# A change to a kernel

A Trainium2 kernel in raw Bass. Each change is traced through the code before it is run; then its result is given, and at the end why.

## The inputs

From the reference program:

~~~python
D_MODEL = 1024
BATCH = 1
SEQ = 256
DEPTH = 2
HEAD_DIM = 64
POOL_WIDTH = D_MODEL // 4
POOL_WINDOWS = (2, 4, 8, 16)
N_POOL_GROUPS = len(POOL_WINDOWS)
POOL_GC = POOL_WIDTH // N_POOL_GROUPS
ATTN_WIDTH = D_MODEL - POOL_WIDTH
N_ATTN_HEADS = ATTN_WIDTH // HEAD_DIM
DIL_PATTERNS = ((128, 1), (512, 4), (2048, 16))
HEADS_PER_PATTERN = N_ATTN_HEADS // len(DIL_PATTERNS)
ROT_DIM = HEAD_DIM // 4
ROPE_THETA = 500000.0
BLK = 128
D_FF = 4 * D_MODEL
PLE_DIM = 256
EPS = 1e-6
DEPTH_2 = 1
GRID_W = 64
CTX_LEN = 256
DN_HEADS = 4
DN_DK = 128
DN_DV = 128
DN_KEY = DN_HEADS * DN_DK
DN_VAL = DN_HEADS * DN_DV
DN_CONV = 3
CHUNK = 64
SC_WIDTH = 512
SC_CONV = 3
FN_GROUPS = 4
FN_GROUP_DIM = 128
FN_WIDTH = FN_GROUPS * FN_GROUP_DIM
N_BRANCH = 3
D_FF_2 = ((8 * D_MODEL // 3 + 255) // 256) * 256
IN_SIZES = (2 * DN_KEY + DN_VAL, DN_VAL, 4 * DN_HEADS, 3 * SC_WIDTH, FN_WIDTH)
N_IN = 2 * DN_KEY + DN_VAL + DN_VAL + 4 * DN_HEADS + 3 * SC_WIDTH + FN_WIDTH
def setup_inputs(seed=0):
    out = dict(first_inputs(seed))
    for name, value in second_inputs(seed + 1).items():
        if name != "x":
            out[name + "_2"] = value
    return out
def setup_inputs(seed=0):
    import zlib
    import numpy as np
    out = dict(_drawn_inputs(seed))
    spreads = {}
    factors = {'norm1': 4.89,
     'pool_scale': 5.317,
     'norm3': 200.0,
     'ctx_2': 34.408,
     'c_ctx_2': 52.512,
     'norm1_g_2': 6.743,
     'dn_onorm_g_2': 178.795,
     'b_gate_2': 8.0,
     'norm2_g_2': 64.0,
     'final_g_2': 28.112,
     'norm2': 7.203,
     'dn_a_log_2': 3.393,
     'dn_dt_bias_2': 3.375,
     'w_fn_out_2': 3.956}
    for name, (base, spread) in spreads.items():
        noise = np.random.default_rng([zlib.crc32(name.encode()), seed]).standard_normal(out[name].shape)
        drawn = base * np.exp(spread * noise) if base else spread * noise
        out[name] = jnp.asarray(drawn.astype(out[name].dtype))
    for name, factor in factors.items():
        out[name] = (out[name] * factor).astype(out[name].dtype)
    return out
~~~

## The kernel

This version passes the check below. Parts that the changes do not touch are left out, as marked.

~~~python
from contextlib import ExitStack
import numpy as np
import concourse.bass as bass
from concourse import mybir
F32 = mybir.dt.float32
F32R = mybir.dt.float32r
I32 = mybir.dt.int32
ALU = mybir.AluOpType
ACT = mybir.ActivationFunctionType
AX = mybir.AxisListType
P = 128
T = 256
# ... lines 13 to 15 left out
DEPTH = 2
# ... lines 17 to 114 left out
LAYER_VECS = (("norm1", KT), ("norm2", KT), ("norm3", KT), ("pool_scale", 2))
# ... lines 116 to 129 left out
Q2, K2, V2, Z2, BA2, SB2, SC2, SX2, FN2 = 0, 512, 1024, 1536, 2048, 2064, 2576, 3088, 3600
# ... lines 131 to 138 left out
class Banks:
    def __init__(self, full, free):
        self.full, self.free = full, free
# ... lines 142 to 144 left out
    def claim(self, pe, name, bank):
        assert name not in self.uses, name
        if self.n_use[bank] > 0:
            pe.wait_ge(self.free[bank], self.n_use[bank])
        self.uses[name] = bank
        self.fulls[name] = self.n_full[bank] + 1
        self.n_use[bank] += 1
        return bank
    def filled(self, mm, bank):
        self.n_full[bank] += 1
        mm.then_inc(self.full[bank], 1)
    def bank(self, name):
        return self.uses[name]
    def wait_full(self, eng, name, nth=0):
        eng.wait_ge(self.full[self.uses[name]], self.fulls[name] + nth)
        return self.uses[name]
def ring(order):
    n = [0]
    def take():
        n[0] += 1
        return order[(n[0] - 1) % len(order)]
    return take
# ... lines 167 to 231 left out
def two_blocks(nc, a, out):
    K, NK = const_columns()
    V, ROWS_A, NV = vec_columns()
    with ExitStack() as ctx:
# ... lines 236 to 238 left out
        def S(name):
            if name not in sems:
                sems[name] = ctx.enter_context(nc.semaphore(name))
            return sems[name]
        kt = sb("consts_sb", [P, NK])
        vec = sb("vec_cols", [P, NV])
# ... lines 245 to 256 left out
        rope_c = sb("rope_cos", [P, T])
        rope_s = sb("rope_sin", [P, T])
# ... lines 259 to 262 left out
        dn_rows = sb("dn_rows", [P, 16])
        neg_a = sb("neg_exp_a", [P, 8])
        mod_cond = sb("silu_c_cols", [P, KT, 32])
        w_ba = sb("w_ba", [P, KT, 16])
# ... lines 267 to 271 left out
        ps = [ctx.enter_context(nc.psum_tensor(f"bank{b}", [P, 512], F32)) for b in range(8)]
        all_hi, all_lo = ([x[:, k, :] for k in range(KT)] for x in (xhi, xlo))
        in_hi = [yhi[:, k, :] for k in range(4)] + all_hi[4:]
        in_lo = [ylo[:, k, :] for k in range(4)] + all_lo[4:]
# ... lines 276 to 293 left out
        ident, ones = col("ident", 0, P), col("ones", 0, P)
# ... lines 295 to 317 left out
        banks = Banks([S(f"bank_full{b}") for b in range(8)], [S(f"bank_free{b}") for b in range(8)])
        block = ctx.enter_context(nc.Block())
        def k_all(w, c, n=256):
            return w[:, c:c + n].rearrange("(k p) n -> p k n", p=P)
        def k_rows(w, r, c=0, n=D):
            return w[r:r + 256, c:c + n].rearrange("(k p) n -> p k n", p=P)
        w_in2 = a["w_in_2"][0]
# ... lines 325 to 374 left out
        for layer in range(DEPTH):
# ... lines 376 to 378 left out
        def chunk(layer, s):
            if s < LAYER_CHUNKS:
                return layer, s
            return (layer + 1, s - LAYER_CHUNKS) if layer + 1 < DEPTH else ("post", s - LAYER_CHUNKS)
        def split_hi(act, name, halves=(0, 1)):
            n = st.width(name)
            for half in halves:
                slot = st.piece(name, half)
                if half == 0:
                    act.wait_ge(landed[st.slot(name)], st.loads(name))
                v = st.pieces(name, half) - PIECES
                if v > 0:
                    act.wait_ge(pieces_done, v)
                nc.scalar.activation(whi[:, slot, 0:n], raw[:, st.slot(name), n * half:n * (half + 1)],
                                     ACT.Copy).then_inc(hi_ready, 1)
        def split_lo(dve, name, halves=(0, 1)):
            n = st.width(name)
            for half in halves:
                slot = st.piece(name, half)
                dve.wait_ge(hi_ready, st.pieces(name, half))
                nc.vector.tensor_tensor(wlo[:, slot, 0:n], raw[:, st.slot(name), n * half:n * (half + 1)],
                                        whi[:, slot, 0:n].bitcast(F32), ALU.subtract).then_inc(lo_ready, 1)
        def ln_exp_tables():
            nc.scalar.preload_act_table_set("natural_log_exp_and_others")
# ... lines 403 to 478 left out
        def pair(b):
            return ps[b][:, :].rearrange("p (m t) -> p m t", m=2)
# ... lines 481 to 716 left out
        def act_delta(act, part, d_, fill):
# ... lines 718 to 733 left out
            for i in range(4 if lat else 2):
# ... lines 735 to 739 left out
                if lat and i < 2:
                    nc.scalar.activation(rs, rs, ACT.Exp, scale=-0.5, bias=lnq_col).then_inc(
                        S("dn_rs"), 1)
                else:
                    nc.scalar.activation(rs, rs, ACT.Exp, scale=-0.5).then_inc(S("dn_rs"), 1)
# ... lines 745 to 758 left out
            for i, g in enumerate(BY_CHUNK):
                if lat:
                    b = W(f"grow{g}")
                    nc.scalar.activation(g_q[:, g, :], ps[b][:, :], ACT.Exp).then_inc(S("lat_egrow"), 1)
                act.wait_ge(*told("dl", i + 1))
                el = scr[1 + i % 2]
                nc.scalar.activation(el, el, ACT.Exp, scale=-1.0).then_inc(S("dn_el"), 1)
                if lat:
                    act.wait_ge(S("lat_du"), i + 1)
                    nc.scalar.activation(g_dec[:, g, :], g_dec[:, g, :], ACT.Exp).then_inc(S("lat_eu"), 1)
                fill(f"T{i}")
            fill("P")
            for n in range(TT):
                nc.scalar.activation(d_.rest(g_X, n), per_pair(ident), ACT.Copy).then_inc(S("dn_XI"), 1)
# ... lines 773 to 1034 left out
        update = relu + relu2
# ... lines 1036 to 1041 left out
        pos_f = early(T)[0:1, :]
        dn_row = early(16)[0:1, :]
# ... lines 1044 to 1054 left out
        first_tables = K["mask"][0]
# ... lines 1056 to 1069 left out
        def _(pe):
            full = banks.filled
            tr = lambda o, x: nc.tensor.transpose(o, x, ident)
            def mod_columns(j):
# ... lines 1074 to 1078 left out
                full(mm, b)
            def mod_chunk(i, take):
                j, r = i // 2, i % 2
                if r == 0:
                    banks.claim(pe, f"mod{j}", take())
                b = banks.bank(f"mod{j}")
                name = ("mod", i)
                if i == 0:
                    pe.wait_ge(S("small_tables"), 1)
# ... lines 1088 to 1093 left out
            def ctx_beta_alpha(take):
                pe.wait_ge(S("w_ba_landed"), 16)
                b = banks.claim(pe, "ctx_ba", take())
                for t in range(TT):
                    for k in range(KT):
                        mm = nc.tensor.matmul(ps[b][:, 16 * t:16 * t + 16], hc[:, k, P * t:P * (t + 1)], w_ba[:, k, :],
                                              start=k == 0, stop=k == KT - 1)
                full(mm, b)
            def features_first(pair_names, src, arrived):
                for c in range(4):
                    arrived(c)
                    b = pair_names(c)
                    for i in range(2):
                        for t in range(TT):
                            at = P * (2 * c + i)
                            mm = tr(ps[b][:, T * i + P * t:T * i + P * (t + 1)], src[:, t, at:at + P])
# ... lines 1110 to 1129 stand in the diff
                def ssq(use, n, b):
                    wait("ssq_in", n, 3)
                    if n != 2:
                        mm = nc.tensor.matmul(ps[b][:, 0:T], ones, red, start=True, stop=True)
                    if n != 3:
                        for t in range(TT):
                            mm = nc.tensor.matmul(ps[b][:, T + 2 * t:T + 2 * t + 2], red[:, P * t:P * (t + 1)],
                                                  ones[:, 0:2], start=True, stop=True)
                    full(mm, b)
                def rotate(s):
                    wait("z_raw", s + 1, 6)
                    b = CL(f"rot{s}")
                    full(nc.tensor.matmul(ps[b][:, :], col("rot", 0, P),
                                          z_raw[s % 2].rearrange("p m t -> p (m t)"), start=True, stop=True), b)
                def scores(n):
                    for hd in HEADS[4 * n:4 * n + 4]:
# ... lines 1146 to 1150 left out
                        full(nc.tensor.matmul(ps[b][:, P:P + T], qh[:, P:T], kh, start=True, stop=True), b)
                for s in range(6):
                    b = C(f"qk{s}")
                    project(pe, (layer, s), lambda m: (b, T * m), KT, in_hi, in_lo,
                            (lambda f: wait("n1_act", f + 1, KT)) if s == 0 else None)
                    if s == 0:
# ... lines 1157 to 1161 left out
                        full(mm, b)
# ... lines 1163 to 1177 left out
                project(pe, (layer, 8), lambda m: (b, T * m), KT, in_hi, in_lo)
                scores(2)
                for kind, x in ATT[layer]:
                    if kind == "T":
# ... lines 1182 to 1187 left out
                        full(tr(ps[b][:, 2 * P:3 * P], e[:, 2 * P:3 * P]), b)
                    elif kind == "V":
# ... lines 1190 to 1202 left out
                        full(mm, b)
# ... lines 1204 to 1206 left out
                    elif kind == "pool":
# ... lines 1208 to 1212 left out
                        full(mm, b)
                    elif kind == "mod":
                        mod_chunk(x, high)
                    elif kind == "modc":
                        mod_columns(x)
                    elif kind == "ctx":
                        if x == 0:
                            pe.wait_ge(S("hc_ready"), 4)
                        project_whole(pe, ("ctx", x), banks.claim(pe, f"ctx_c{x}", high()), hc)
                    elif kind == "ba":
                        ctx_beta_alpha(low)
                todo = list(range(10, 46))
                def step():
# ... lines 1226 to 1238 left out
                    else:
                        if j == 0:
                            for b in range(4):
                                banks.claim(pe, (layer, f"down{b}"), b)
# ... lines 1243 to 1269 left out
            take = ring(range(8))
            C = lambda use: banks.claim(pe, use, take())
            def sum_tiles(b, src, signal, before, per):
                for k in range(KT):
                    if k % per == 0:
                        pe.wait_ge(S(signal), before + k // per + 1)
                    mm = nc.tensor.matmul(ps[b][:, 0:T], ones, src[:, k, :], start=k == 0, stop=k == KT - 1)
                full(mm, b)
            b = C("norm1")
            for k in range(KT):
# ... lines 1280 to 1284 left out
                mm = nc.tensor.matmul(ps[b][:, 0:T], ones, pre_x[:, k, :], start=k == 0, stop=k == KT - 1)
            full(mm, b)
# ... lines 1287 to 1294 left out
            pe_lat_inputs(pe, take)
            pe_delta(pe, "lat", D_LAT, take, filler("lat", lat_fill))
            l = n_tiles + len(LAT_FILL)
            for g in range(4):
                pe.wait_ge(S("fn_u"), g // 2 + 1)
                for t in range(TT):
                    b = C(f"fch{g}{t}")
                    full(nc.tensor.matmul(ps[b][:, 0:T], fn_u[g // 2][:, g % 2, P * t:P * (t + 1)], col("dft_ch", 0, T),
                                          start=True, stop=True), b)
            for i in range(2):
                pe.wait_ge(S("o_sq"), i + 1)
                b = C(f"onorm{i}")
                full(nc.tensor.matmul(ps[b][:, :], ones, scr[i], start=True, stop=True), b)
            for c in range(2):
# ... lines 1309 to 1317 left out
                full(mm, b)
# ... lines 1319 to 1335 left out
            def ffn_out(j, l):
                if j == 0:
                    for b in range(4):
                        banks.claim(pe, f"ffo{b}", b)
# ... lines 1340 to 1342 left out
            high = ring([4, 5, 6, 7])
            for j in range(nff):
                for x in "ab":
                    b = banks.claim(pe, f"ff{x}{j}", high())
# ... lines 1347 to 1358 left out
            sum_tiles(banks.claim(pe, "final2", 4), pre_x, "sq_tiles", 5, 2)
            for half in range(2):
                for t in range(TT):
# ... lines 1362 to 1366 left out
                    full(mm, b)
        @block.scalar
        def _(act):
            full = lambda use: banks.wait_full(act, use)
            free = lambda ins, b: ins.then_inc(banks.free[b], 1)
            def mod_copy(j):
                act.wait_ge(direct_done, st.direct["mod", 2 * j + 1] + 1)
                nc.scalar.activation(mod_rows[j % 4], ps[banks.bank(f"mod{j}")][:, :], ACT.Copy).then_inc(S("mod_copied"), 1)
            def rms(b, n, scale, out, power=-0.5, bias=eps_col):
                free(nc.scalar.activation(out, ps[b][:, 0:n], ACT.Ln, scale=scale, bias=bias), b)
                act.drain()
                return nc.scalar.activation(out, out, ACT.Exp, scale=power)
            act.dma_start(pos_i, a["positions"]).then_inc(S("small_landed"), 16)
            act.dma_start(dn_row, a["dn_row"]).then_inc(S("small_landed"), 16)
            for c in range(2):
# ... lines 1382 to 1389 stand in the diff
            act.wait_ge(S("side_free"), 1)
# ... lines 1391 to 1412 stand in the diff
                wait = lambda name, n, per: act.wait_ge(S(name), layer * per + n)
                done = lambda s: act.wait_ge(pieces_done, st.pieces((layer, s), 1))
                def norm_hi(name, at, ready, tiles=range(KT), to=all_hi):
                    for k in tiles:
                        ready(k)
                        nc.scalar.activation(to[k], h[:, k, :], ACT.Identity,
                                             scale=vec[:, layer * LV + at + k:layer * LV + at + k + 1]).then_inc(
# ... lines 1420 to 1422 left out
                def ctx_rows(s):
# ... lines 1424 to 1427 left out
                            act.drain()
                    if s == 3:
                        nc.scalar.activation(tok_rstd, tok_rstd, ACT.Ln, scale=1.0 / D, bias=eps_col)
                        act.drain()
                        nc.scalar.activation(tok_rstd, tok_rstd, ACT.Exp, scale=-0.5)
                        act.drain()
# ... lines 1434 to 1440 stand in the diff
                b = W("p")
                nc.scalar.activation(phi[:, :, :], pair(b), ACT.Copy).then_inc(S("p_hi"), 1)
                for s in range(6):
                    if s:
                        split_hi(act, chunk(layer, s + 1))
                    done(s)
                    if s == 1:
                        if layer == 0:
                            act.wait_ge(S("w_ba_landed"), 16)
                            nc.scalar.activation(ba_hi[:, :, :], w_ba[:, :, :], ACT.Copy).then_inc(S("w_ba_hi"), 1)
# ... lines 1451 to 1453 left out
                        nc.scalar.activation(rstd_w[:, :], rstd_w[:, :], ACT.Exp, scale=-0.5).then_inc(S("rstd_1"), 1)
# ... lines 1455 to 1459 left out
                    free(nc.scalar.activation(z_raw[s % 2], pair(bank(f"qk{s}")), ACT.Copy), bank(f"qk{s}"))
# ... lines 1461 to 1473 left out
                def values(c):
                    done((6, 7, 9)[c])
                    b = bank(f"v{c}")
                    for t in range(TT):
                        ins = nc.scalar.activation(v_t[:, t, 256 * c:256 * (c + 1)], ps[b][:, T * t:T * (t + 1)],
                                                   ACT.Copy, scale=rstd_w[:, T + 2 * t:T + 2 * t + 1])
                    free(ins, b)
                    act.drain().then_inc(S("v_ready"), 1)
                def exps(first, last):
                    for n in range(first, last):
# ... lines 1484 to 1486 left out
                        for t in range(TT):
                            e = prob[:, hd, P * t:P * t + P * (t + 1)]
                            nc.scalar.activation(e, e, ACT.Exp, scale=QSCALE, bias=nb[:, g, batch, i, t:t + 1],
                                                 accum_out=sm[:, g, batch, i, t:t + 1])
                        if n % 6 == 5:
                            wait("top_ready", batch + 1, 2)
                            nc.scalar.activation(ex[:, :, batch], dm[:, :, batch], ACT.Exp, scale=QSCALE)
                            act.drain().then_inc(S("exp_ready"), 1)
                split_hi(act, chunk(layer, 7))
                values(0)
                split_hi(act, chunk(layer, 8))
                exps(0, 4)
                values(1)
                split_hi(act, chunk(layer, 9))
                exps(4, 8)
                if layer == CTX_LAYER:
                    split_hi(act, chunk(layer, 10))
                exps(8, 12)
                for kind, x in ATT[layer]:
                    if kind == "T":
# ... lines 1507 to 1510 left out
                        free(nc.scalar.activation(probT[:, i % 4, :], ps[b][:, 0:384], ACT.Copy), b)
                        act.drain().then_inc(S("probT_ready"), 1)
                        if layer != CTX_LAYER and i == 5:
                            split_hi(act, chunk(layer, 10))
                        if i == (3 if layer == CTX_LAYER else 9):
                            split_hi(act, chunk(layer, 11))
                    elif kind == "V":
                        b = W(f"pv{x}")
                        nc.scalar.activation(xhi[:, 2 + x, :], ps[b][:, 0:T], ACT.Copy).then_inc(S("cat_hi"), 1)
                    elif kind == "v2":
                        values(2)
                    elif kind == "pool":
                        b = W("pool")
                        for i in range(2):
                            at = layer * LV + 24 + i
                            ins = nc.scalar.activation(xhi[:, i, :], ps[b][:, T * i:T * (i + 1)], ACT.Copy,
                                                       scale=vec[:, at:at + 1])
# ... lines 1528 to 1534 left out
                if layer == CTX_LAYER:
# ... lines 1536 to 1538 left out
                    ln_exp_tables()
                todo = list(range(10, 46))
                def step():
                    s = todo.pop(0)
                    kind, j = KIND.get(s, ("out", s - 10))
                    if kind == "out":
                        if j < 3:
                            split_hi(act, chunk(layer, 12 + j))
# ... lines 1547 to 1550 left out
                    split_hi(act, chunk(layer, s + 1))
                    if kind == "up":
# ... lines 1553 to 1557 left out
                        nc.scalar.activation(yhi[:, 2 * (j % 2):2 * (j % 2) + 2, :], relu2[j % 2],
                                             ACT.Copy).then_inc(S("relu_hi"), 1)
                        if j == SSQ2_AT - 2:
                            square_tiles()
                        if j == SSQ2_AT:
# ... lines 1563 to 1565 left out
                            nc.scalar.activation(inv_ms, inv_ms, ACT.Exp, scale=-1.0).then_inc(S("inv_ms"), 1)
# ... lines 1567 to 1613 left out
            act.wait_ge(S("h1_ready"), 4 * DEPTH)
# ... lines 1615 to 1620 left out
            rms(W("final"), T, 1.0 / D, rope_c[:, :]).then_inc(S("post_rstd"), 1)
# ... lines 1622 to 1668 left out
            for c in range(2):
                b = W(f"fpos{c}")
                nc.scalar.activation(yhi[:, 2 * c:2 * c + 2, :], pair(b), ACT.Copy).then_inc(S("branch_hi"), 1)
            for n, br in enumerate((2, 1, 0)):
                for c in range(4):
# ... lines 1674 to 1685 left out
                    if n and c == 0:
                        src = (sc_y, o_n)[n - 1]
                        act.wait_ge(S("sc_done") if n == 1 else S("o_done"), 1)
                        for i in range(2):
                            nc.scalar.activation(yhi[:, 2 * i:2 * i + 2, :], src[:, 2 * i:2 * i + 2, :],
                                                 ACT.Copy).then_inc(S("branch_hi"), 1)
# ... lines 1692 to 1695 left out
            for k in range(KT):
                act.wait_ge(S("y_merged"), 8 + k // 2 + 1)
                nc.scalar.activation(xhi[:, k, :], merged[:, k, :], ACT.Copy).then_inc(S("merged_hi"), 1)
# ... lines 1699 to 1707 left out
            for j in range(FF2 // 256):
# ... lines 1709 to 1713 left out
                free(nc.scalar.activation(ff_s[j % 2], pair(b), ACT.Silu), b)
                act.drain().then_inc(S("ff_s"), 1)
                if j == FF2 // 256 - 1:
                    ln_exp_tables()
# ... lines 1718 to 1720 left out
                nc.scalar.activation(yhi[:, 2 * (j % 2):2 * (j % 2) + 2, :], ff_p[j % 2], ACT.Copy).then_inc(
# ... lines 1722 to 1727 left out
            for n in range(2):
# ... lines 1729 to 1732 left out
                free(nc.scalar.activation(ffo_rows[2 * n], ps[2 * n][:, :], ACT.Copy), 2 * n)
# ... lines 1734 to 1737 left out
            for c in range(4):
                if c % 2 == 0:
                    b = W(f"y_out{c}")
                    free(nc.scalar.activation(y_rows[:, c % 2, 512 * (c // 2):512 * (c // 2 + 1)], ps[b][:, :],
                                              ACT.Copy), b)
                    act.drain().then_inc(S(f"y_rows{c // 2}"), 1)
        @block.vector
        def _(dve):
            v = nc.vector
            full = lambda use: banks.wait_full(dve, use)
# ... lines 1748 to 1752 left out
            def modulated(src, gain, shift, name, act_name, before=0):
                for k in range(KT + 2):
# ... lines 1755 to 1757 left out
                    if k >= 2:
                        dve.wait_ge(S(name[1]), before + k - 1)
                        v.scalar_tensor_tensor(xlo[:, k - 2, :], mt[:, k - 2, :], shift(k - 2),
                                               xhi[:, k - 2, :].bitcast(F32), ALU.add,
                                               ALU.subtract).then_inc(S(act_name), 1)
            def rotary_angles():
                turns = rstd_b[:, 0:T]
                v.tensor_scalar(turns, rope_s[:, :], 1.0 / TWO_PI, MAGIC, ALU.mult, ALU.add)
                dve.drain()
                v.tensor_scalar(turns, turns, MAGIC, None, ALU.subtract)
                for part in (PI_A, PI_B, PI_C):
                    dve.drain()
                    v.scalar_tensor_tensor(rope_s[:, :], turns, -part, rope_s[:, :], ALU.mult, ALU.add)
                dve.drain()
                v.tensor_scalar(rope_c[:, :], rope_s[:, :], np.pi / 2, None, ALU.add)
                dve.drain()
                v.tensor_scalar(turns, rope_c[:, :], np.pi, TWO_PI, ALU.is_gt, ALU.mult)
                dve.drain()
                v.tensor_tensor(rope_c[:, :], rope_c[:, :], turns, ALU.subtract)
                dve.drain()
                edge = 3.1415925
                v.tensor_scalar(rope_c[:, :], rope_c[:, :], edge, -edge, ALU.min, ALU.max)
                v.tensor_scalar(rope_s[:, :], rope_s[:, :], edge, -edge, ALU.min, ALU.max)
                dve.drain().then_inc(S("rope_arg"), 1)
            def mod_sum(j):
                b = full(f"mod{j}")
                bm = vec[:, V["b_mod_2"] + 4 * j:V["b_mod_2"] + 4 * j + 4].unsqueeze(2).broadcast_to([P, 4, 2])
# ... lines 1785 to 1791 left out
                if j == MOD_PAIRS - 1:
                    dve.drain()
                    gain_of(2, "norm2_g_2", 32, 0)
                    fn = vec[:, V["final_norm"]:V["final_norm"] + KT]
# ... lines 1796 to 1799 left out
            def gain_of(i, norm, tile, j):
                n = V[norm]
                v.scalar_tensor_tensor(gains[:, i, :], modc[:, tile:tile + KT, j], 1.0, vec[:, n:n + KT], ALU.add, ALU.mult)
            dve.wait_ge(S("small_landed"), 32)
            v.tensor_copy(pos_f, pos_i).then_inc(S("pos_ready"), 1)
            b = full("rows")
            v.tensor_copy(dn_rows[:, :], ps[b][:, T:T + 16])
            free(v.tensor_scalar(rope_s[:, :], ps[b][:, 0:T], col("inv_freq"), None, ALU.mult), b)
            dve.drain().then_inc(S("rope_arg"), 1)
# ... lines 1809 to 1818 stand in the diff
                wait = lambda name, n, per: dve.wait_ge(S(name), layer * per + n)
                done = lambda s: dve.wait_ge(pieces_done, st.pieces((layer, s), 1))
                gain = lambda at: vec[:, layer * LV + at:layer * LV + at + 1]
                def norm_lo(name, at, tiles=range(KT), hi=all_hi, lo=all_lo, before=0):
                    for k in tiles:
                        wait(name + "_hi", before + k + 1, KT)
                        v.scalar_tensor_tensor(lo[k], h[:, k, :], gain(at + k),
                                               hi[k].bitcast(F32), ALU.mult, ALU.subtract).then_inc(
# ... lines 1827 to 1830 left out
                split_lo(dve, chunk(layer, 1))
# ... lines 1832 to 1834 left out
                free(v.tensor_tensor(plo[:, :, :], pair(b), phi[:, :, :].bitcast(F32), ALU.subtract), b)
                dve.drain().then_inc(S("p_act"), 1)
                def rotated(s):
                    b = W(f"rot{s}")
                    free(v.tensor_tensor(z_sin[s % 2], pair(b), wide(tab_s, 2), ALU.mult), b)
# ... lines 1840 to 1860 left out
                def greatest(batch):
# ... lines 1862 to 1866 left out
                    for g in range(3):
                        v.tensor_tensor(flat(dm, g), flat(mx, g), top[:, batch], ALU.subtract)
# ... lines 1869 to 1890 left out
                for s in range(1, 6):
                    split_lo(dve, chunk(layer, s + 1))
                    if s == 1:
                        wait("rstd_1", 1, 1)
                        if layer == 0:
                            dve.wait_ge(S("w_ba_hi"), 1)
                            v.tensor_tensor(ba_lo[:, :, :], w_ba[:, :, :], ba_hi[:, :, :].bitcast(F32),
# ... lines 1898 to 1904 stand in the diff
                    rotated(s - 1)
# ... lines 1906 to 1911 stand in the diff
                weights(0)
                done(8)
                b = bank("u")
                free(v.tensor_tensor(win[0][:, :, PADW:], pair(b), wide(rstd_w[:, 0:T], 2), ALU.mult), b)
                dve.drain().then_inc(S("u_ready"), 1)
                maxima(8, 12)
                if layer == CTX_LAYER:
                    split_lo(dve, chunk(layer, 10))
                weights(1)
                n = 0
                for kind, x in ATT[layer]:
# ... lines 1923 to 1931 left out
                    if n == 3:
                        split_lo(dve, chunk(layer, 11 if layer == CTX_LAYER else 10))
                    if n == 6 and layer != CTX_LAYER:
                        split_lo(dve, chunk(layer, 11))
                    n += 1
                    wait("cat_hi", n, 7)
                    if kind == "V":
                        b = bank(f"pv{x}")
                        free(v.tensor_tensor(xlo[:, 2 + x, :], ps[b][:, 0:T], xhi[:, 2 + x, :].bitcast(F32),
                                             ALU.subtract), b)
                    else:
                        b = bank("pool")
                        for i in range(2):
                            ins = v.scalar_tensor_tensor(xlo[:, i, :], ps[b][:, T * i:T * (i + 1)], gain(24 + i),
                                                         xhi[:, i, :].bitcast(F32), ALU.mult, ALU.subtract)
# ... lines 1947 to 1950 left out
                def step():
                    s = todo.pop(0)
                    kind, j = KIND.get(s, ("out", s - 10))
                    if kind == "out":
                        if j:
                            split_lo(dve, chunk(layer, 11 + j))
# ... lines 1957 to 1959 left out
                        free(v.tensor_tensor(hc_, hc_, pair(b), ALU.add), b)
# ... lines 1961 to 1964 left out
                    split_lo(dve, chunk(layer, s + 1))
                    if kind == "up":
# ... lines 1967 to 1970 left out
                        v.tensor_tensor(ylo[:, y2, :], relu2[j % 2], yhi[:, y2, :].bitcast(F32), ALU.subtract).then_inc(
# ... lines 1972 to 1981 left out
                split_lo(dve, chunk(layer, 47))
# ... lines 1983 to 1991 left out
                for c in range(4):
                    b = W(f"h3{c}")
                    hc_ = h[:, 2 * c:2 * c + 2, :]
                    free(v.tensor_tensor(hc_, hc_, pair(b), ALU.add), b)
                    dve.drain().then_inc(S("h3_ready"), 1)
                    if c == 1:
                        split_lo(dve, chunk(layer, 48))
                        norm_lo("n3", 2 * KT, range(0, 2))
                norm_lo("n3", 2 * KT, range(2, 8))
                split_lo(dve, chunk(layer, 49))
                sum_squares(3)
                split_lo(dve, chunk(layer, 50))
                wait("rstd_3", 1, 1)
                def gate_in(c):
                    done(48 + c)
                    b = bank(f"gate{c}")
                    free(v.tensor_tensor(update[c], pair(b), wide(rstd[:, :], 2), ALU.mult), b)
                    dve.drain().then_inc(S("gate_in"), 1)
                def gated(c):
# ... lines 2011 to 2013 left out
                    free(v.tensor_tensor(update[c], update[c], pair(b), ALU.mult), b)
# ... lines 2015 to 2017 left out
                def next_input(c):
                    if layer + 1 < DEPTH:
                        norm_lo("n1", LV, range(2 * c, 2 * c + 2), in_hi, in_lo, KT)
# ... lines 2021 to 2023 left out
                split_lo(dve, chunk(layer, 51))
# ... lines 2025 to 2090 left out
            for c in range(2):
                b = bank(f"fpos{c}")
                dve.wait_ge(S("branch_hi"), c + 1)
                free(v.tensor_tensor(ylo[:, 2 * c:2 * c + 2, :], pair(b), yhi[:, 2 * c:2 * c + 2, :].bitcast(F32),
                                     ALU.subtract), b)
                dve.drain().then_inc(S("branch_act"), 1)
            def merged_lo(c):
                for k in (2 * c, 2 * c + 1):
                    dve.wait_ge(S("merged_hi"), k + 1)
                    v.tensor_tensor(xlo[:, k, :], merged[:, k, :], xhi[:, k, :].bitcast(F32), ALU.subtract).then_inc(
                        S("merged_act"), 1)
            for n in range(3):
                for c in range(4):
                    nxt(l)
                    if n and c == 0:
                        src = (sc_y, o_n)[n - 1]
                        for i in range(2):
                            dve.wait_ge(S("branch_hi"), 2 * n + i + 1)
                            s2 = slice(2 * i, 2 * i + 2)
                            v.tensor_tensor(ylo[:, s2, :], src[:, s2, :], yhi[:, s2, :].bitcast(F32),
                                            ALU.subtract).then_inc(S("branch_act"), 1)
                    l += 1
                for i in range(2):
# ... lines 2114 to 2116 left out
                    for c in (2 * i, 2 * i + 1):
                        b = bank(f"y{n}{c}")
                        s2 = slice(2 * c, 2 * c + 2)
                        if n == 0:
                            free(v.tensor_tensor(merged[:, s2, :], pair(b), gate[:, s2, :], ALU.mult), b)
                        else:
                            free(v.tensor_tensor(ff_s[c % 2], pair(b), gate[:, s2, :], ALU.mult), b)
# ... lines 2124 to 2144 left out
            for j in range(FF2 // 256):
# ... lines 2146 to 2153 left out
                free(v.tensor_tensor(ff_p[j % 2], ff_s[j % 2], pair(b), ALU.mult), b)
# ... lines 2155 to 2157 left out
                v.tensor_tensor(ylo[:, y2, :], ff_p[j % 2], yhi[:, y2, :].bitcast(F32), ALU.subtract).then_inc(
# ... lines 2159 to 2180 left out
                    dve.drain().then_inc(S(f"y_rows{c // 2}"), 1)
        @block.gpsimd
        def _(pool):
            g = nc.gpsimd
            g.memset(mod_cond[:, :, :], 0.0)
            g.memset(pool_w[:, :, :], 0.0)
# ... lines 2187 to 2193 stand in the diff
                    pool.wait_ge(S("z_raw"), layer * 6 + s + 1)
# ... lines 2195 to 2200 stand in the diff
                    g.tensor_tensor(win[n + 1][:, :, PADW:], win[n][:, :, PADW:], win[n][:, :, PADW - sh:PADW + T - sh],
                                    ALU.add)
                    pool.drain()
                cnt = col("inv_cnt", 0, 2 * T).rearrange("p (i t) -> p i t", i=2)
                for n in range(4):
# ... lines 2206 to 2208 left out
                for n in range(4):
                    i, e = n // 2, slice(HEAD * (n % 2), HEAD * (n % 2 + 1))
                    g.tensor_tensor(win[0][e, i, PADW:], win[n + 1][e, i, PADW:], win[0][e, i, PADW:], ALU.subtract)
# ... lines 2212 to 2214 left out
            for c in range(3):
                pool.wait_ge(S("h1_ready"), 4 * (DEPTH - 1) + c + 1)
# ... lines 2217 to 2223 left out
        def _(sp):
            def slot_free(n):
# ... lines 2226 to 2228 left out
                if before in st.split:
                    sp.wait_ge(lo_ready, st.pieces(before, 1))
                else:
                    sp.wait_ge(direct_done, st.direct[before] + 1)
            def load(n):
                name, src, size = st.chunks[n]
                slot_free(n)
                dst = raw[:, n % RAW, 0:size].rearrange("p (k n) -> p k n", k=src.shape[1])
                sp.dma_start(dst, src).then_inc(landed[n % RAW], 16)
            sp.dma_start(kt[:, 0:first_tables], a["consts"][:, 0:first_tables]).then_inc(S("consts"), 16)
# ... lines 2239 to 2255 stand in the diff
                             y_rows[:, :, 512 * c:512 * (c + 1)]).then_inc(S("stored"), 16)
            sp.wait_ge(S("stored"), 32)
_INS = ["x", "p", "positions", "w_in", "pool_w", "w_out", "w_up", "w_down", "w_gate", "w_ple", "ctx_2", "w_mod_2", "w_in_2",
        "w_dn_out_2", "w_sc_out_2", "w_fn_out_2", "w_gate_2", "w_o_2", "w_ffn_in_2", "w_ffn_out_2"]
def kernel(**inputs):
# ... lines 2261 to 2263 left out
    rows = [np.asarray(inputs[n])[l] for l in range(DEPTH) for n, _ in LAYER_VECS]
    rows += [np.asarray(inputs[n]) for n, _ in TILE_A + TILE_B]
    arrays["vec_rows"] = np.concatenate([r.reshape(-1, P) for r in rows], 0)
    arrays["dn_row"] = np.concatenate([np.asarray(inputs[n]).reshape(1, -1) for n in ("dn_a_log_2", "dn_dt_bias_2")], 1)
    arrays["consts"] = const_tables()
# ... lines 2269 to 2275 left out
~~~

## The check

Each version is built for the chip and then run in the instruction-level simulator with its race detector on. The run must end, and the outputs must be finite and agree with the reference within bounds. A version can fail by a data race, a semaphore race, a deadlock, NaN or inf, wrong values, a read of memory that it has not written, or a refusal by the build. The simulator fills memory that was never written with NaN and refuses most reads of bytes that still belong to an earlier tile.

## Change 1, to the kernel above

~~~diff
--- before.py
+++ after.py
@@ -1110,20 +1110,20 @@
                     full(mm, b)
             take = ring(range(8))
             pe.wait_ge(S("consts"), 16)
+            pe.wait_ge(S("pos_ready"), 1)
+            b = banks.claim(pe, "rows", take())
+            nc.tensor.matmul(ps[b][:, 0:T], ones[0:1, :], pos_f, start=True, stop=True)
+            full(nc.tensor.matmul(ps[b][:, T:T + 16], ones[0:1, :], dn_row, start=True, stop=True), b)
             pe.wait_ge(S("rows_landed"), 16 * 2)
             b = banks.claim(pe, "vec", take())
             nc.tensor.transpose(ps[b][:, 0:ROWS_A], rows_ab[0:ROWS_A, 0:P], ident[0:ROWS_A, 0:ROWS_A])
             nb_rows = NV - ROWS_A
             full(nc.tensor.transpose(ps[b][:, ROWS_A:NV], rows_ab[0:nb_rows, P:2 * P], ident[0:nb_rows, 0:nb_rows]), b)
-            pe.wait_ge(S("pos_ready"), 1)
-            b = banks.claim(pe, "rows", take())
-            nc.tensor.matmul(ps[b][:, 0:T], ones[0:1, :], pos_f, start=True, stop=True)
-            full(nc.tensor.matmul(ps[b][:, T:T + 16], ones[0:1, :], dn_row, start=True, stop=True), b)
             features_first(lambda c: banks.claim(pe, f"x{c}", take()), in_tok,
                            lambda c: pe.wait_ge(S(f"x_landed{c // 2}"), 16) if c % 2 == 0 else None)
             for layer in range(DEPTH):
                 W = lambda use: banks.wait_full(pe, (layer, use))
-                low, high = ring([0, 1, 2, 3]), ring([4, 5, 6, 7])
+                low, high = ring([0, 1, 2, 3]), ring([4, 5, 6, 7] if layer else [6, 7, 4, 5])
                 CL = lambda use: banks.claim(pe, (layer, use), low())
                 C = lambda use: banks.claim(pe, (layer, use), high())
                 wait = lambda name, n, per: pe.wait_ge(S(name), layer * per + n)
@@ -1382,8 +1382,7 @@
                 e = slice(D // 2 * c, D // 2 * (c + 1))
                 act.dma_start(in_tok[:, :, e], a["x"][0].rearrange("(t p) d -> p t d", p=P)[:, :, e]).then_inc(
                     S(f"x_landed{c}"), 16)
-            act.dma_start(w_ba[:, :, :], k_all(w_in2, BA2, 16)).then_inc(S("w_ba_landed"), 16)
-            act.dma_start(kt[:, first_tables:NK], a["consts"][:, first_tables:NK]).then_inc(S("tables"), 16)
+            nc.scalar.preload_act_table_set("silu_and_others")
             b = full("vec")
             free(nc.scalar.activation(vec[:, :], ps[b][:, 0:NV], ACT.Copy), b)
             act.drain()
@@ -1391,22 +1390,28 @@
             cc = V["c_2"]
             nc.scalar.activation(mod_cond[:, :, 0:2].rearrange("p k j -> p j k"),
                                  vec[:, cc:cc + 16].rearrange("p (j k) -> p j k", j=2), ACT.Silu)
-            act.wait_ge(S("rope_arg"), 2)
-            nc.scalar.activation(rope_s[:, :], rope_s[:, :], ACT.Sin)
-            nc.scalar.activation(rope_c[:, :], rope_c[:, :], ACT.Sin)
-            ln_exp_tables()
-            nc.scalar.activation(neg_a[:, :], dn_rows[:, 0:8], ACT.Exp)
-            act.drain().then_inc(S("small_tables"), 1)
             for c in range(4):
                 b = full(f"x{c}")
-                nc.scalar.activation(h[:, 2 * c:2 * c + 2, :], pair(b), ACT.Copy)
                 for m in range(2):
                     k = 2 * c + m
                     nc.scalar.activation(in_hi[k], ps[b][:, T * m:T * (m + 1)], ACT.Identity,
                                          scale=vec[:, k:k + 1]).then_inc(S("n1_hi"), 1)
-                act.drain().then_inc(banks.free[b], 1)
-                if c % 2 == 1:
-                    split_hi(act, (0, 0), (c // 2,))
+                if c == 0:
+                    act.wait_ge(S("rope_arg"), 2)
+                    nc.scalar.activation(rope_s[:, :], rope_s[:, :], ACT.Sin)
+                    nc.scalar.activation(rope_c[:, :], rope_c[:, :], ACT.Sin)
+                if c == 1:
+                    split_hi(act, (0, 0), (0,))
+            split_hi(act, (0, 0), (1,))
+            act.dma_start(w_ba[:, :, :], k_all(w_in2, BA2, 16)).then_inc(S("w_ba_landed"), 16)
+            split_hi(act, (0, 1))
+            for c in range(4):
+                b = banks.bank(f"x{c}")
+                act.wait_ge(S("n1_act"), 2 * c + 2)
+                free(nc.scalar.activation(h[:, 2 * c:2 * c + 2, :], pair(b), ACT.Copy), b)
+            ln_exp_tables()
+            nc.scalar.activation(neg_a[:, :], dn_rows[:, 0:8], ACT.Exp)
+            act.drain().then_inc(S("small_tables"), 1)
             for layer in range(DEPTH):
                 W = lambda use: full((layer, use))
                 bank = lambda use: banks.bank((layer, use))
@@ -1434,7 +1439,8 @@
                         for t in range(TT):
                             nc.scalar.activation(in_tok[:, t, :], in_tok[:, t, :], ACT.Copy, scale=tok_rstd[:, t:t + 1])
                         act.drain().then_inc(S("ctx_scaled"), 1)
-                split_hi(act, chunk(layer, 1))
+                if layer:
+                    split_hi(act, chunk(layer, 1))
                 if layer == CTX_LAYER:
                     act.dma_start(in_tok, a["ctx_2"][0].rearrange("(t p) d -> p t d", p=P)).then_inc(S("ctx_landed"), 16)
                 square_tiles()
@@ -1809,10 +1815,12 @@
             rotary_angles()
             for k in range(KT):
                 dve.wait_ge(S("n1_hi"), k + 1)
-                v.scalar_tensor_tensor(in_lo[k], h[:, k, :], vec[:, k:k + 1], in_hi[k].bitcast(F32),
-                                       ALU.mult, ALU.subtract).then_inc(S("n1_act"), 1)
-                if k % 4 == 3:
-                    split_lo(dve, (0, 0), (k // 4,))
+                b = banks.bank(f"x{k // 2}")
+                v.scalar_tensor_tensor(in_lo[k], ps[b][:, T * (k % 2):T * (k % 2 + 1)], vec[:, k:k + 1],
+                                       in_hi[k].bitcast(F32), ALU.mult, ALU.subtract).then_inc(S("n1_act"), 1)
+                if k == 3:
+                    split_lo(dve, (0, 0), (0,))
+            split_lo(dve, (0, 0), (1,))
             for layer in range(DEPTH):
                 W = lambda use: full((layer, use))
                 bank = lambda use: banks.bank((layer, use))
@@ -1898,7 +1906,6 @@
                                             ALU.subtract).then_inc(S("w_ba_split"), 2)
                             dve.wait_ge(S("small_tables"), 1)
                             v.tensor_scalar(neg_a[:, :], neg_a[:, :], -1.0, None, ALU.mult)
-                            dve.wait_ge(S("tables"), 16)
                         v.tensor_tensor(tab_c, rope_c[:, :], rstd_w[:, 0:T], ALU.mult)
                         v.tensor_tensor(tab_s, rope_s[:, :], rstd_w[:, 0:T], ALU.mult)
                         dve.drain().then_inc(S("tab_ready"), 1)
@@ -1906,6 +1913,7 @@
                 split_lo(dve, chunk(layer, 7))
                 rotated(5)
                 split_lo(dve, chunk(layer, 8))
+                dve.wait_ge(S("tables"), 16)
                 maxima(0, 4)
                 split_lo(dve, chunk(layer, 9))
                 maxima(4, 8)
@@ -2187,7 +2195,6 @@
             for x in win:
                 g.memset(x[:, :, 0:PADW], 0.0)
             pool.drain().then_inc(S("side_free"), 1)
-            pool.wait_ge(S("tables"), 16)
             for layer in range(DEPTH):
                 pool.wait_ge(S("tab_ready"), layer + 1)
                 for s in range(6):
@@ -2195,6 +2202,7 @@
                     if s >= 2:
                         pool.wait_ge(S("qk_ready"), layer * 6 + s - 1)
                     g.tensor_tensor(z_cos[s % 2], z_raw[s % 2], wide(tab_c, 2), ALU.mult).then_inc(S("z_cos"), 1)
+                pool.wait_ge(S("tables"), 16)
                 pool.wait_ge(S("u_ready"), layer + 1)
                 for n in range(4):
                     sh = 1 << n
@@ -2239,17 +2247,17 @@
             sp.dma_start(rows_ab[0:ROWS_A, 0:P], a["vec_rows"][0:ROWS_A, :]).then_inc(S("rows_landed"), 16)
             sp.dma_start(rows_ab[0:NV - ROWS_A, P:2 * P], a["vec_rows"][ROWS_A:NV, :]).then_inc(S("rows_landed"), 16)
             for n, (name, _, _) in enumerate(st.chunks):
-                if name in [(layer, 0) for layer in range(DEPTH)]:
+                load(n)
+                if n == 4:
+                    sp.dma_start(kt[:, first_tables:NK], a["consts"][:, first_tables:NK]).then_inc(S("tables"), 16)
+                if name in ((0, 1), (1, 0)):
                     layer = name[0]
-                    load(n)
                     sp.wait_ge(S("side_free"), layer + 1)
                     sp.dma_start(p_tok, a["p"][layer, 0].rearrange("(t q) d -> q t d", q=P)).then_inc(S("side_landed"), 16)
                     for i in range(2):
                         e = slice(HEAD * i, HEAD * (i + 1))
                         sp.dma_start(pool_w[e, :, e], a["pool_w"][layer].rearrange("(i s) c d -> s c i d", s=2)[i]).then_inc(
                             S("side_landed"), 16)
-                else:
-                    load(n)
             for c in range(2):
                 sp.wait_ge(S(f"y_rows{c}"), 2)
                 sp.dma_start(out[0].rearrange("(t p) d -> p t d", p=P)[:, :, 512 * c:512 * (c + 1)],
~~~

### Trace

1. Hunks in diff order.
 - PE prologue: "rows" is claimed before "vec". Layer 0's `high` ring becomes 6,7,4,5.
 - Act prologue: the `w_ba` DMA moves later, the tables DMA leaves this queue, and a silu preload is added.
 - Act: `in_hi` is made before the `h` copy, and Sin runs after x0. (0,0) and (0,1) are split before the `h` copies. Exp and `small_tables` come last.
 - Act layer start: `split_hi(chunk(layer,1))` runs only when `layer` is nonzero.
 - DVE: `in_lo` reads `ps[b]` instead of `h`, and the second half of (0,0) is split after the loop.
 - DVE and Pool: the `tables` waits move later.
 - SP: tables go out after load 4, and side loads follow (0,1) and (1,0).

2. PE banks. The claims now give rows=0, vec=1, x0..x3=2..5. The consumers look banks up by name (`full("rows")`, `full("vec")`, `banks.bank(f"x{c}")`). "rows" waits on `pos_ready`, which DVE raises after `small_landed` reaches 32. Both inputs `pos_f` and `dn_row` are covered, since the two small DMAs total 32. `ones` is covered by `consts` 16. DVE's copy and multiply free bank 0, and Act's copy frees bank 1. Neither producer waits on the other, so swapping them makes no cycle.

3. Free counts. Each x bank previously got one increment from a drain. Now `free(...activation(h...), b)` gives one. A later claim of bank 2 waits for free[2] >= 1, as before. The order 6,7,4,5 is the same set of four banks, so the first two high uses touch unused banks and the third waits for x2. `Banks.claim` counts per bank, so the rotation disturbs no count.

4. Can the delayed `h` copy close a cycle? Act must pass `split_hi(act, (0, 1))` first. That split may wait on `pieces_done` if PIECES is small, and the value of PIECES is left out. In the worst case it waits for PE to finish pieces of (0,0). PE claims qk0 on bank 6, which has no earlier user, and needs `n1_act` and `lo_ready`. DVE supplies these from `n1_hi` and `hi_ready`, all raised by Act before that point. No `h` copy stands in that path. The old code also split (0,1) before waiting for "p". Next, `act.wait_ge(n1_act, 2c+2)` reaches 2, 4, 6, 8, and DVE raises exactly 8. No cycle appears.

5. DVE's new source. For k=0 it reads bank 2, columns 0..255. For k=3 it reads bank 3, columns 256..511. For k=7 it reads bank 5, columns 256..511. PE's fill is ordered through Act: Act waits for full, its Identity raises `n1_hi`, and DVE waits for k+1. `vec` was drained on Act before any `n1_hi`. The `scalar_tensor_tensor` has one PSUM tensor, one SBUF tensor and an SBUF pointer, so the single-PSUM-input rule holds. PE may overwrite bank 2 only after Act's copy. That copy comes after `n1_act` 2, hence after both DVE reads.

6. Is one bank read by both engines at once? For c=1, Act reads k=2 and raises `n1_hi` 3, then reads k=3 from the same bank 3. DVE may start k=2 on bank 3 meanwhile, with no wait between them. The Trainium skill's PSUM page says that reads against reads on one bank and quadrant raise a collision on hardware. This is a real exposure on silicon. The check is the simulator's race detector. The accesses are both reads and their columns are disjoint (256..511 against 0..255), so no byte has a conflicting order. Whether the detector raises a bank conflict for two reads is not shown. The later `h` copies are different: Act reads bank c only after DVE has left it. This question stays open.

7. Values. `h` was a plain copy of the same PSUM words. `in_hi` used PSUM before too, and `in_lo` now subtracts from PSUM times gain, which is the same number. Each tile keeps its own scale `vec[:, k:k + 1]`.

8. First readers of `h`. Act's `square_tiles` follows `act.drain().then_inc(small_tables)`, which is after the copies. DVE waits for `small_tables` at s=1 of layer 0, so later DVE updates of `h` are ordered. The helper between p and s=1 on DVE is partly left out. The printed scheme has Act squaring, so no earlier DVE read of `h` is shown.

9. Rotary and decay rows. Act waits for `rope_arg` 2 before Sin. DVE reaches 2 at the end of `rotary_angles`, before its k loop, and needs nothing from Act until then but the two small DMAs, which Act issues first. Bank "rows" is filled first, so PE blocks nothing here. `rope_c` is read at s=1 after `small_tables`, whose drain follows Sin. `dn_rows` was drained by DVE before its first `rope_arg`. `mod_cond` zeroing is covered by `side_free`, and PE's mod 0 waits for `small_tables`.

10. Table sets. The silu preload precedes Copy and Silu, and Exp needs another set. The ScalarE page says that a compiler pass puts a load before each activation that needs one. Explicit preloads already exist here, and the new name has the same form. A switch costs time only.

11. Split order. Act produces (0,0) half 0 after x1, then half 1, then both halves of (0,1). DVE consumes half 0 after k=3, then half 1, then (0,1) at layer start. `hi_ready` thus counts 1, 2, 3, 4 in the same order as before. The guard `if layer:` removes only the duplicate, and layer 1 keeps its own split.

12. SP. For n=0, 1 the loads go out, then side loads wait for `side_free` 1, which Pool raises from its memsets alone. After n=4 the tables DMA is issued. If load 4 waits for a slot, it waits on an early chunk's `lo_ready`. DVE's first `tables` wait now comes after splitting chunk 8, so that early chunk is not behind it. Name (1,0) still gets `side_free` 2. Each layer has one side batch, so `side_landed` is unchanged.

13. Late tables. Between the old and new DVE wait stand `tab_c`, `tab_s`, the rotations and the splits. The printed ones read `rope_*`, `rstd_w`, `tab_s`, the `rot{s}` banks, `raw` and `whi`. Pool's z_cos reads `tab_c`, and `inv_cnt` is read after the new Pool wait. The tail from `mask` is presumably used by `maxima`, which follows the new wait. `rot` is read by PE behind no `tables` wait in the old order either: `z_raw` 1 comes from Act at s=0, while DVE waited at s=1. It must therefore lie before the mask for that passing order to be sound. Later PE uses such as `dft_ch` follow DVE's wait. The bodies at 1840-1890 are left out.

14. `w_ba`. Its DMA is now issued after the (0,0) splits. PE and Act both wait for `w_ba_landed` 16, and DVE waits for `w_ba_hi`. The first uses are at s=1, later on Act's queue, so nothing precedes the load.

15. Weighing. Counts, bank releases and producers agree in every printed line. The riskiest new access is DVE's PSUM read of the x banks. Its bytes are closed by `n1_hi` before and by `act.wait_ge(S("n1_act"), 2 * c + 2)` after. The remaining threat is a bank conflict between two reads, certain to be possible but harmless in data, followed by hidden aliasing of early buffers. The forecast is a pass, with a data-race report as the main alternative.

Verdict before the run: it passes the check (chance of passing: 69 in 100).

### Result

The version failed with a data race.

~~~text
PsumBankConflict: PSUM bank conflict (core 0): DVE READ(bank2) and the earlier Activation READ(bank2) both use PSUM bank 2, partitions 0-31, and nothing orders them: the earlier instruction is Activation instruction #8 and engine DVE is only synchronized with Activation instructions through #7.
Prior Instruction I-9746 : ACT Activation out=[dt.float32r@side_hi_set+256:[[1024, 128], [1, 256]]] in=[dt.float32@bank2_set+256:[[512, 128], [1, 256]], 0, dt.float32@vec_cols_set+1:[[221, 128], [1, 1]], 0] func=ActivationFunctionType.Identity  update:S[n1_hi]++1
Current Instruction I-11830 : DVE TensorScalarPtr wait:S[n1_hi]>=1 out=[dt.float32r@side_lo_set:[[1024, 128], [1, 256]]] in=[dt.float32@bank2_set:[[512, 128], [1, 256]], dt.float32@vec_cols_set:[[221, 128], [1, 1]], dt.float32@side_hi_set:[[1024, 128], [1, 256]]] op0=AluOpType.mult reverse0=False op1=AluOpType.subtract reverse1=False apply_transpose=False is_tensor_scalar_addr=False is_scalar_tensor_tensor=True is_tensor_tensor_scan=False negate_second_output=False  update:S[n1_act]++1
~~~

## Trying a fix

Step 6 of the trace found this overlap and left it open. The message shows it at k=0: DVE waits for `n1_hi` 1 and reads bank 2, while Act's second Identity still reads columns 256..511. DVE must wait for both Identities of the bank.

~~~diff
--- before.py
+++ after.py
@@ -1815,5 +1815,5 @@
             rotary_angles()
             for k in range(KT):
-                dve.wait_ge(S("n1_hi"), k + 1)
+                dve.wait_ge(S("n1_hi"), 2 * (k // 2) + 2)
                 b = banks.bank(f"x{k // 2}")
                 v.scalar_tensor_tensor(in_lo[k], ps[b][:, T * (k % 2):T * (k % 2 + 1)], vec[:, k:k + 1],
~~~

DVE now waits for 2, 4, 6 or 8 before it reads banks 2 to 5, so both Identities on a bank precede its reads, and `n1_act` still orders the later `h` copy behind them. Act reaches each count without needing `n1_act`, so no cycle forms, and no count changes. A hidden second fault remains possible, mainly a constant read before `tables` or an early reader of `h` in a left-out line. A pass is the likelier outcome. Chance of passing: 80 in 100.

The patched version passed the check.

The run confirms that the patched order passes the check; the patched version was not run on a chip. The patch cures the fault by ordering every DVE read of an x bank behind both of Act's Identities on it. It gives up the overlap of DVE's even tile with Act's second Identity on the same bank. The rest of the change stays. The wait at odd k repeats a count already reached.

## Why change 1 failed

The rule goes by bank and 32-partition quadrant, not by bytes: accesses of two engines must be ordered even when both are reads and their columns are disjoint. The Trainium skill's PSUM page states it. Before the change DVE read `h` in SBUF, so Act alone read the x banks.

Results on a chip can be wrong too: the PSUM page reports `PSUM_COLLISION`, status 1004 and mostly wrong data for simultaneous ScalarE and VectorE reads of one bank and quadrant.

The trace in hindsight. Step 6 found the right kind of pair and cited the right rule, using bank 3 at c=1, though bank 2 at c=0 comes first. It then let "no byte has a conflicting order" weigh against the rule and left the question open. The cited page counts reads against reads, with disjoint columns, as collisions, so the step should have forecast a failure. Step 15 called the conflict "certain to be possible but harmless in data", which contradicts the page's measured wrong data.

Step 5 checked one-input legality and the later overwrite, both sound, but did not cover Act's second read of the bank. Step 13 inferred from the old waits where `rot` must lie, and said that the tail from `mask` was "presumably" used by `maxima`; neither is shown by a printed line. The patched version passed the check with these moved waits kept.

To carry over. When a change moves an operand from SBUF to a PSUM bank that another engine still reads or writes, check that every access of that engine to the bank and quadrant is ordered before or after the new one, reads and disjoint columns included. Where a semaphore is raised per half-bank tile, a reader on another engine needs the count for the whole bank, unless the first engine's later accesses to the bank wait for that reader.
